# A change to a kernel

A Trainium2 kernel in raw Bass. Each change is traced through the code before it is run; then its result is given, and at the end why.

## The inputs

From the reference program:

~~~python
D_MODEL = 1024
BATCH = 1
SEQ = 256
DEPTH = 2
N_EVEN = (DEPTH + 1) // 2
N_ODD = DEPTH // 2
MEM_LEN = 256
NORM_EPS = 1e-6
MLA_HEADS = 8
MLA_NOPE = 64
MLA_ROPE = 32
MLA_QK = MLA_NOPE + MLA_ROPE
MLA_V = 64
MLA_Q_RANK = 384
MLA_KV_RANK = 256
ROPE_BASE = 10000.0
Q_BLOCK = 128
RW_HEADS = 8
RW_HEAD = 64
RW_DIM = RW_HEADS * RW_HEAD
RW_DECAY_LORA = 64
RW_AAA_LORA = 64
RW_GATE_LORA = 128
RW_LN_EPS = 64e-5
MLA_IN = MLA_Q_RANK + MLA_KV_RANK + MLA_ROPE
RW_IN = 3 * RW_DIM + RW_DECAY_LORA + RW_AAA_LORA + RW_GATE_LORA
EVEN_IN = MLA_IN + RW_IN
EVEN_MIX = MLA_HEADS * MLA_V + RW_DIM
SSM_INNER = 2 * D_MODEL
SSM_HEAD = 64
SSM_HEADS = SSM_INNER // SSM_HEAD
SSM_GROUPS = 4
SSM_STATE = 128
SSM_CONV = 4
SSM_CHUNK = 256
SSM_CONV_DIM = SSM_INNER + 2 * SSM_GROUPS * SSM_STATE
ODD_IN = SSM_INNER + SSM_CONV_DIM + SSM_HEADS
X_HEADS = 4
X_HEAD = 128
X_DIM = X_HEADS * X_HEAD
FFN_HIDDEN = -((-8 * D_MODEL) // (3 * 256)) * 256
EPS = 1e-6
CONV_WIDTH = 4
LRU_BLOCKS = 8
def setup_inputs(seed=0):
    out = dict(first_inputs(seed))
    for name, value in second_inputs(seed + 1).items():
        if name != "x":
            out[name + "_2"] = value
    return out
def setup_inputs(seed=0):
    import zlib
    import numpy as np
    out = dict(_drawn_inputs(seed))
    spreads = {}
    factors = {'mla_q_norm': 3.19,
     'mla_q_hnorm': 3.383,
     'mla_k_hnorm': 4.449,
     'xa_norm_x': 3.919,
     'xa_norm_mem': 2.769,
     'xa_q_hnorm': 3.499,
     'xa_k_hnorm': 3.944,
     'ln_mix_2': 2.69,
     'ln_ffn_2': 2.677,
     'e_lru_b_a_2': 8.0,
     'e_lru_b_i_2': 4.09,
     'e_q_norm_2': 8.0,
     'e_k_norm_2': 8.0,
     'e_sinks_2': 24.368,
     'o_out_norm_2': 21.594}
    for name, (base, spread) in spreads.items():
        noise = np.random.default_rng([zlib.crc32(name.encode()), seed]).standard_normal(out[name].shape)
        drawn = base * np.exp(spread * noise) if base else spread * noise
        out[name] = jnp.asarray(drawn.astype(out[name].dtype))
    for name, factor in factors.items():
        out[name] = (out[name] * factor).astype(out[name].dtype)
    return out
~~~

## The kernel

This version passes the check below. Parts that the changes do not touch are left out, as marked.

~~~python
from contextlib import ExitStack
import numpy as np
import concourse.bass as bass
from concourse import mybir
F32 = mybir.dt.float32
F32R = mybir.dt.float32r
I32 = mybir.dt.int32
U32 = mybir.dt.uint32
ALU = mybir.AluOpType
ACT = mybir.ActivationFunctionType
AX = mybir.AxisListType.X
P = 128
T = 256
TT = T // P
D = 1024
KD = D // P
# ... lines 17 to 56 left out
    at, where = 0, {}
# ... lines 58 to 75 left out
    at, where = 0, {}
# ... lines 77 to 89 left out
def laid_out_experts(inputs):
# ... lines 91 to 94 left out
    w = np.asarray(inputs["o_moe_w_down_2"][0]).reshape(8, 7, 2, 2, P, D)
# ... lines 96 to 105 left out
    def at(self):
        return self.sem, self.count
# ... lines 108 to 113 left out
def build(nc, a, out, stages=None):
    with ExitStack() as ctx:
        def new_semaphore(name):
# ... lines 117 to 120 left out
        h_sb = sb("h", TT * D)
# ... lines 122 to 137 left out
        ARENA = (27040 - SMALL - D // 2 - 8) // 8 * 8
        squares = sb("squares_of_h", D // 2)
        h_sums = sb("sums_of_h", 8)[:, 0:2 * TT].rearrange("p (t n) -> p t n", t=TT)
        arena_base = nc.sbuf_base
        arena = sb("arena", ARENA)
# ... lines 143 to 148 left out
        x_parts = (x_high, x_low)
        PIECES, PIECE = 6, 1024
        piece_ring = nc.alloc_sbuf_tensor_at("pieces_high", [P, PIECES * PIECE], F32R,
                                             offset=arena_base + 4 * (ARENA - KD * T - PIECES * PIECE))
        piece_turn, piece_free = [0], [None] * PIECES
# ... lines 154 to 172 left out
        def room(cols, dt=F32):
            ap = arena[:, top[0]:top[0] + cols]
            top[0] += cols
            assert top[0] <= ARENA, top[0]
            return ap if dt == F32 else ap.bitcast(dt)
# ... lines 178 to 188 left out
        def room3(n, m):
            return room(n * m).rearrange("p (n m) -> p n m", m=m)
        V, S, M, G = (Lane(new_semaphore, n) for n in ("vector", "scalar", "tensor", "gpsimd"))
        block = ctx.enter_context(nc.Block())
        waited = {}
        def unseen(eng, *marks):
            for m in marks:
                if isinstance(m, list):
                    yield from unseen(eng, *m)
                elif m is not None and m[1] > waited.get((eng.engine, m[0].name), 0):
                    waited[eng.engine, m[0].name] = m[1]
                    yield m
        def enter(stage, keep=0, tensor_too=True):
            before = [lane.at() for lane in (V, S, M, G) if lane.count]
            for lane in (V, S, M, G):
# ... lines 204 to 220 left out
            top[0] = keep
# ... lines 222 to 244 left out
        def pass_over_first_slot(loads):
            turn, used = slot_turn[0], 0
            while used < loads:
# ... lines 248 to 252 left out
                if s is slots[0]:
# ... lines 254 to 266 left out
        def transpose_tiles(src, n_k, ready, dst, gain=None, gain_ready=None):
            marks = []
            for k0 in range(0, n_k, 2):
# ... lines 270 to 281 left out
                if gain is None:
# ... lines 283 to 298 left out
            return V.at() if gain is not None else S.at()
        def transpose_split(src, n_k, ready, high, low, gain, gain_ready, between=None):
            for k0 in range(0, n_k, 2):
                ks = range(k0, min(k0 + 2, n_k))
                if between is not None and k0 == n_k // 2:
                    between()
                bank = take_bank()
                @block.tensor
                def _(pe):
                    for due in unseen(pe, bank.free, ready(k0) if callable(ready) else ready):
                        pe.wait_ge(*due)
                    for k in ks:
                        for t in range(TT):
                            at = (k - k0) * T + t * P
                            last = pe.transpose(bank.ap[:, at:at + P], src[:, t, k * P:(k + 1) * P], ident)
                    last.then_inc(*M.tick())
                turned = M.at()
                part = lambda k: bank.ap[:, (k - k0) * T:(k - k0 + 1) * T]
                @block.scalar
                def _(act):
                    for due in unseen(act, gain_ready):
                        act.wait_ge(*due)
                    act.wait_ge(*turned)
                    for k in ks:
                        if gain is None:
                            act.copy(high[:, k, :], part(k)).then_inc(*S.tick())
                        else:
                            act.activation(high[:, k, :], part(k), ACT.Identity, scale=gain[:, k:k + 1]).then_inc(*S.tick())
                rounded = S.at()
                @block.vector
                def _(dve):
                    for due in unseen(dve, gain_ready):
                        dve.wait_ge(*due)
                    dve.wait_ge(*rounded)
                    for k in ks:
                        rest = high[:, k, :].bitcast(F32)
                        if gain is None:
                            dve.tensor_tensor(low[:, k, :], part(k), rest, ALU.subtract).then_inc(*V.tick())
                        else:
                            dve.scalar_tensor_tensor(out=low[:, k, :], in0=part(k), scalar=gain[:, k:k + 1], in1=rest,
                                                     op0=ALU.mult, op1=ALU.subtract).then_inc(*V.tick())
                bank.free = V.at()
            return V.at()
        def reciprocal_root(x, n, ready):
            @block.gpsimd
            def _(pool):
                for due in unseen(pool, ready):
                    pool.wait_ge(*due)
                pool.tensor_tensor(x, x, const("minus_half")[:, 0:n], ALU.pow).then_inc(*G.tick())
            return G.at()
        def row_rstd(src, n, ready, eps=EPS):
# ... lines 350 to 366 left out
        def sum_squares(t, half):
            added = V.at()
            @block.scalar
            def _(act):
# ... lines 371 to 373 left out
                act.activation(squares[:], h[:, t, half * 512:(half + 1) * 512], ACT.Square, scale=D ** -0.5,
# ... lines 375 to 385 left out
        def scaled_h(scaled):
            rstd, have = rstd_of_h()
            marks = []
            @block.vector
            def _(dve):
                dve.wait_ge(*have)
                for half in range(2):
# ... lines 393 to 395 left out
                    marks.append(V.at())
            return lambda k0: marks[k0 // 4]
        def norm_rows(src, n, ready, eps=EPS):
# ... lines 399 to 407 left out
        def norm_turned(src, n, ready, dst, gain, gain_ready, early=None, between=None):
            if early is None:
# ... lines 410 to 417 left out
        def project(lhs, n_k, w, n_cols, ready, take, first_col=0, rows=P, loaded=None):
            chunk = 512 if n_k <= 8 else 256
            for c0 in range(0, n_cols, chunk):
                n = min(chunk, n_cols - c0)
                if loaded is None:
                    slot, view, _, landed = load_weights(w[:, first_col + c0:first_col + c0 + n], (rows, n_k, n))
                else:
                    slot, view, _, landed = loaded
                    view = view[:, :, c0:c0 + n]
                for t in range(TT):
# ... lines 428 to 437 left out
                    bank.free = take(bank.ap[:, 0:n], M.at(), t, c0, n)
        on_pool = [True]
        def split_piece(view, low_view, shape, landed, after=None):
            at = piece_turn[0] % PIECES
# ... lines 442 to 445 left out
            def _(act):
                for due in unseen(act, landed, piece_free[at], after):
# ... lines 448 to 450 left out
            def take_rest():
                if at % 2 or not on_pool[0]:
# ... lines 453 to 458 left out
                def _(pool):
                    pool.wait_ge(*rounded)
                    pool.tensor_tensor(low_view, view, high.bitcast(F32), ALU.subtract).then_inc(*G.tick())
                return G.at()
            return high, at, take_rest
        def run_ahead(i, count, split_one, split, parts_ready):
            if 0 <= i + PIECES - 1 < count and i + PIECES - 1 not in split:
                split_one(i + PIECES - 1)
            if 0 <= i + PIECES - 2 < count and i + PIECES - 2 not in parts_ready:
                parts_ready[i + PIECES - 2] = split[i + PIECES - 2][2]()
        def project_parts(lhs, n_k, w, n_cols, ready, take, first_col=0, after=None, during={}):
            rows = P
            chunk = 512 if n_k <= 8 else 256
            pieces, split, parts_ready = [], {}, {}
            for c0 in range(0, n_cols, chunk):
                n = min(chunk, n_cols - c0)
                each = max(1, PIECE // n)
                pieces += [(c0, n, k0, min(k0 + each, n_k)) for k0 in range(0, n_k, each)]
            slot_of_chunk = {}
            def split_one(i):
                c0, n, k0, k1 = pieces[i]
                if k0 == 0:
                    slot_of_chunk[c0] = load_weights(w[:, first_col + c0:first_col + c0 + n], (rows, n_k, n))
                _, view, low, landed = slot_of_chunk[c0]
                split[i] = split_piece(view[:, k0:k1, :], low[:, k0:k1, :], (rows, k1 - k0, n), landed, after)
# ... lines 484 to 491 stand in the diff
                run_ahead(i, len(pieces), split_one, split, parts_ready)
                if k0 == 0:
                    two = [take_bank() for _ in range(TT)]
                slot, _, low, _ = slot_of_chunk[c0]
                high, at, _ = split[i]
                @block.tensor
                def _(pe):
                    for due in unseen(pe, [b.free for b in two], ready, parts_ready[i]):
                        pe.wait_ge(*due)
                    for k in range(k0, k1):
                        for t in range(TT):
                            tok = slice(t * P, (t + 1) * P)
                            last = passes(pe, two[t].ap[:, 0:n], tuple(x[0:rows, k, tok] for x in lhs),
                                          (high[:, k - k0, :], low[:, k, :]), start=(k == 0), stop=(k == n_k - 1))
                    last.then_inc(*M.tick())
                piece_free[at] = slot.free = M.at()
                if k1 == n_k:
                    for t in range(TT):
                        two[t].free = take(two[t].ap[:, 0:n], slot.free, t, c0, n)
                if i in during:
                    during[i]()
# ... lines 513 to 516 left out
        def project_few(parts, n, ready, dst, turned_sb=None):
            slot, low, high, at, parts_ready = parts
            turned_sb = room(T) if turned_sb is None else turned_sb
            bank, bank2 = take_bank(), take_bank()
            @block.tensor
            def _(pe):
                for due in unseen(pe, bank.free, ready, parts_ready):
# ... lines 524 to 551 left out
        def copy_out(dst):
            def take(ps, mark, t, c0, n):
# ... lines 554 to 565 left out
            return take
# ... lines 567 to 573 left out
        def both():
            return [V.at(), S.at()]
# ... lines 576 to 614 left out
        def attention(q, k, v, heads, d, dv, scale, y, ready, mask=None, causal=False, sink=None):
# ... lines 616 to 639 left out
            def scores(i):
# ... lines 641 to 654 left out
                def _(dve):
                    for due in unseen(dve, have, weights.get(i - 2), sum_used.get(i - 4)):
                        dve.wait_ge(*due)
                    if mask is not None:
# ... lines 659 to 665 left out
                    if sink is not None:
# ... lines 667 to 672 left out
                def _(act):
# ... lines 674 to 678 left out
                    if sink is not None:
                        act.activation(sm["es"], sm["nm"], ACT.Exp, bias=sink[:, i:i + 1]).then_inc(*S.tick())
                weights[i] = S.at()
            def turn_weights(i):
# ... lines 683 to 685 left out
                def _(dve):
                    for due in unseen(dve, weights[i]):
                        dve.wait_ge(*due)
                    if sink is not None:
# ... lines 690 to 742 left out
        def paired_attention(qkv, H, KVH, N, scale, y, ready, mask, sink, during):
# ... lines 744 to 753 left out
            def _(pool):
                for due in unseen(pool, ready):
                    pool.wait_ge(*due)
                for t in range(TT):
                    pool.tensor_copy(twice[:, t].rearrange("p j (s n) -> p j s n", s=2),
                                     qkv[:, t, H * N:HK * N].rearrange("p (j n) -> p j n", n=N).unsqueeze(2).to_broadcast([P, KVH, 2, N])
                                     ).then_inc(*G.tick())
            doubled = G.at()
# ... lines 762 to 891 left out
            for n in range(pairs + 3):
# ... lines 893 to 900 left out
                if n < len(during):
                    during[n]()
            return V.at()
        def invert(groups, during={}):
# ... lines 905 to 918 left out
            for n, s in enumerate(LEVELS):
                for g in groups:
                    @block.gpsimd
                    def _(pool):
                        for due in unseen(pool, g["ready"], g.get("level_used")):
                            pool.wait_ge(*due)
                        pool.tensor_tensor(r4(g["NL"]), g["NT"], wide(const(f"level{s}")), ALU.mult).then_inc(*G.tick())
                    level = G.at()
# ... lines 927 to 944 left out
                    g["y_have"] = S.at()
                final = n == len(LEVELS) - 1
                for g in groups:
                    bz, bzt = take_bank(), take_bank()
                    @block.tensor
                    def _(pe):
                        for due in unseen(pe, bz.free, bzt.free, g["y_have"]):
# ... lines 952 to 970 left out
                if n in during:
                    during[n]()
        def mla_and_rwkv():
            QR, KVR, RO, NO, HD = 384, 256, 32, 64, 96
            H = 8
            RW = 512
            MI = QR + KVR + RO
            IN = MI + 3 * RW + 256
# ... lines 979 to 982 left out
            proj = room3(TT, IN)
            y = room3(TT, D)
            keep = top[0]
            def x_turned(first_piece):
                normed = norm_turned(h, D, dict(enumerate(x_landed)), x_parts, g_in, columns_landed, between=first_piece)
# ... lines 988 to 995 left out
            project_parts(x_parts, KD, a["ev_w_in"][0], IN, x_turned, copy_out(proj))
            have = both()
# ... lines 998 to 1012 left out
            mem_ready = memory_once()
            top[0] = keep
# ... lines 1015 to 1058 left out
            write_shift = rwkv_shift(proj[:, :, MI:IN], have)
            loaded, mu = rwkv_load(have, uq[0])
            top[0] = before_norms
            s1, s1_ready = norm_rows(proj[:, :, 0:QR], QR, have)
            s2, s2_ready = norm_rows(proj[:, :, QR:QR + KVR], KVR, have)
            n1 = transpose_tiles(s1, 3, s1_ready, cqT, g_q, params_landed)
            n2 = transpose_tiles(s2, 2, s2_ready, ckvT, g_kv, params_landed)
            shifted = write_shift(loaded[0], mu)
            project(cqT, 3, a["mla_w_uq"][0], H * HD, n1, copy_out(q), loaded=uq)
            q_have = both()
            uq[0].free = [uq[0].free, shifted]
# ... lines 1070 to 1072 left out
            project(ckvT, 2, a["mla_w_ukv"][0], H * 128, n2, copy_out(kv), loaded=ukv)
            kv_have = both()
            for half in range(2):
                product = memory_product(0, half, mem_ready[0], shifted)
# ... lines 1077 to 1082 left out
            def _(pool):
                for due in unseen(pool, kv_have):
                    pool.wait_ge(*due)
                for t in range(TT):
                    pool.tensor_copy(kh[t][:, :, 0:NO], kvh[t][:, :, 0:NO]).then_inc(*G.tick())
                    pool.tensor_copy(kh[t][:, :, NO:HD], proj[:, t, QR + KVR:MI].unsqueeze(1).to_broadcast([P, H, RO])
                                     ).then_inc(*G.tick())
            k_have = G.at()
# ... lines 1091 to 1093 left out
                for t in range(TT):
                    cos, sin = (x[:, t, :].unsqueeze(1).to_broadcast([P, H, 16]) for x in tables)
                    rotated = rotate(xh[t][:, :, NO:NO + 16], xh[t][:, :, NO + 16:HD], cos, sin, None,
                                     [done_q, done_k, rope_ready, V.at()], hs)
            top[0] = before_norms
# ... lines 1099 to 1114 stand in the diff
        def rwkv_load(have, shared):
            RW = 512
            par = Params("rwkv", by_sync=True)
            @block.sync
            def _(sp):
                for due in unseen(sp, have):
                    sp.wait_ge(*due)
            mu = par.load(shared.ap[:, SLOT - 3 * RW - 256:SLOT], a["rw_mu"][0].partition_broadcast(P))
            top[0] = ARENA - 3 * RW - 6 * RW
            w2a2 = room(RW)
            for j, n in enumerate(("rw_w2", "rw_a2")):
                par.load(w2a2[64 * j:64 * j + 64, :], a[n][0])
            g2 = par.load(room(RW), a["rw_g2"][0])
            names = ("rw_w0", "rw_a0", "rw_k_k", "rw_k_a", "rw_ln_g", "rw_ln_b")
            dead_rows = arena[:, top[0]:top[0] + 4 * RW]
            rows = {n: par.rows(a[n][0], RW) for n in names}
            r_k = par.rows(a["rw_r_k"][0].rearrange("h n -> (h n)"), RW)
            return (par, rows, r_k, w2a2, g2, dead_rows), mu
        def rwkv_shift(p, have):
            slot = take_slot()
            assert slot is memory_slot
# ... lines 1136 to 1154 left out
            def write(par, mu):
                @block.vector
                def _(dve):
                    for due in unseen(dve, (shift_sem, 64)):
                        dve.wait_ge(*due)
                    dve.wait_ge(*par.landed())
                    dve.wait_ge(*zeroed)
                    dve.tensor_tensor(prev, prev, p, ALU.subtract).then_inc(*V.tick())
                    dve.wait_ge(*V.at())
                    dve.tensor_tensor(prev, prev, mu.unsqueeze(1).to_broadcast([P, TT, wide]), ALU.mult).then_inc(*V.tick())
                    dve.wait_ge(*V.at())
# ... lines 1166 to 1172 stand in the diff
            shifted = None
            decay, lr, gate, kk = (room3(TT, RW) for _ in range(4))
            base = top[0]
            r, k, v = (p[:, :, i * RW:(i + 1) * RW] for i in range(3))
            lora = p[:, :, 3 * RW:]
            @block.scalar
            def _(act):
                for due in unseen(act, shifted):
                    act.wait_ge(*due)
                act.activation(lora[:, :, 0:64], lora[:, :, 0:64], ACT.Tanh).then_inc(*S.tick())
# ... lines 1183 to 1185 left out
            for j in range(2):
# ... lines 1187 to 1197 left out
                def _(dve):
                    for due in unseen(dve, shifted):
# ... lines 1200 to 1234 left out
            product = memory_half(0)
# ... lines 1236 to 1243 left out
            scratch = room3(TT, RW)
            by_head = lambda x: x.rearrange("p t (h n) -> p (t h) n", n=N)
            both_tiles = lambda x: x.unsqueeze(1).to_broadcast([P, TT, RW])
# ... lines 1247 to 1263 left out
            def _(dve):
                dve.tensor_scalar(scratch, lr, 1.0, None, ALU.subtract).then_inc(*V.tick())
                dve.wait_ge(*V.at())
                dve.tensor_tensor(scratch, scratch, both_tiles(rows["rw_k_a"]), ALU.mult).then_inc(*V.tick())
                dve.wait_ge(*V.at())
                dve.scalar_tensor_tensor(out=k, in0=scratch, scalar=1.0, in1=k, op0=ALU.add, op1=ALU.mult).then_inc(*V.tick())
            keys_have = V.at()
            top_now, top[0] = top[0], base + 7680
            bonus, rk = room(TT * H), room3(TT, RW)
            top[0] = top_now
            @block.gpsimd
            def _(pool):
                pool.wait_ge(*keys_have)
                pool.tensor_tensor(rk, r, k, ALU.mult).then_inc(*G.tick())
            unscaled_read = G.at()
            @block.gpsimd
            def _(pool):
                pool.wait_ge(*unscaled_read)
                pool.tensor_tensor(rk, rk, both_tiles(r_k), ALU.mult).then_inc(*G.tick())
            rk_have = G.at()
# ... lines 1284 to 1289 left out
            up, down = room3(TT, RW), room3(TT, RW)
# ... lines 1291 to 1365 left out
            idle = [None, None]
# ... lines 1367 to 1369 left out
            for t in range(TT):
                groups = [dict(work[g], mv=work[g]["TTm"].rearrange("p (h n) -> p h n", h=4)) for g in range(2)]
                copied = []
                def turn_pair(i):
# ... lines 1374 to 1384 left out
                    def _(act):
                        for due in unseen(act, turned, idle[0], idle[1], scaled):
# ... lines 1387 to 1390 left out
                def pair_scores(i):
# ... lines 1392 to 1403 left out
                    for g in range(2):
                        @block.vector
                        def _(dve):
                            for due in unseen(dve, have, idle[g]):
# ... lines 1408 to 1429 left out
                def sum_bonus():
                    @block.vector
                    def _(dve):
                        for due in unseen(dve, rk_have):
                            dve.wait_ge(*due)
                        dve.tensor_reduce(bonus, by_head(rk), AX, ALU.add).then_inc(*V.tick())
# ... lines 1436 to 1474 left out
                for g, w in enumerate(groups):
# ... lines 1476 to 1497 left out
                    idle[g] = M.at()
# ... lines 1499 to 1507 left out
                            dve.tensor_tensor(state[half[g], :].rearrange("p (h n) -> p h n", h=4),
                                              bank2.ap[half[g], 0:256].rearrange("p (h n) -> p h n", h=4),
                                              carry[half[g], :].unsqueeze(2).to_broadcast([N, 4, N]),
                                              ALU.mult).then_inc(*V.tick())
                        bank2.free = V.at()
# ... lines 1513 to 1518 stand in the diff
            yh = [y[:, t, :].rearrange("p (h n) -> p h n", n=N) for t in range(TT)]
            vh = [v[:, t, :].rearrange("p (h n) -> p h n", n=N) for t in range(TT)]
            sv = stats.rearrange("p (t h) -> p t h", t=TT)
            bv = bonus.rearrange("p (t h) -> p t h", t=TT)
            spare = kk
# ... lines 1524 to 1526 left out
            def _(dve):
                for due in unseen(dve, out_ready, idle[0], idle[1]):
# ... lines 1529 to 1535 left out
                    dve.tensor_tensor(yh[t], yh[t], wide(sv[:, t, :]), ALU.subtract).then_inc(*V.tick())
                dve.wait_ge(*V.at())
                dve.tensor_tensor(spare, y, y, ALU.mult).then_inc(*V.tick())
                dve.wait_ge(*V.at())
                for t in range(TT):
                    dve.tensor_reduce(sv[:, t, :], sh[t], AX, ALU.add).then_inc(*V.tick())
# ... lines 1542 to 1547 stand in the diff
                for t in range(TT):
                    dve.tensor_tensor(yh[t], yh[t], wide(sv[:, t, :]), ALU.mult).then_inc(*V.tick())
                    dve.tensor_tensor(sh[t], vh[t], wide(bv[:, t, :]), ALU.mult).then_inc(*V.tick())
                dve.wait_ge(*V.at())
                dve.tensor_tensor(y, y, both_tiles(rows["rw_ln_g"]), ALU.mult).then_inc(*V.tick())
                dve.tensor_tensor(spare, spare, both_tiles(rows["rw_ln_b"]), ALU.add).then_inc(*V.tick())
# ... lines 1554 to 1558 left out
        def project_turned(w, first_col, n_tiles, ready, take):
            behind = []
            for c0 in range(0, n_tiles, 4):
                slot, view, _, landed = load_weights(w[:, first_col + c0 * P:first_col + (c0 + 4) * P], (P, KD, 4 * P))
                for j in range(4):
# ... lines 1564 to 1573 left out
                    bank.free = take(c0 + j, bank.ap[:, 0:T], M.at())
# ... lines 1575 to 1580 left out
        def turned_parts(w, first_col, n_tiles):
            split, parts_ready, loaded = {}, {}, {}
            def split_one(i):
                c0, j = i // 4 * 4, i % 4
                if j == 0:
                    loaded[c0] = load_weights(w[:, first_col + c0 * P:first_col + (c0 + 4) * P], (P, KD, 4 * P))
                _, view, low, landed = loaded[c0]
                cols = slice(j * P, (j + 1) * P)
                split[i] = split_piece(view[:, :, cols], low[:, :, cols], (P, KD, P), landed)
            def early():
                for i in range(2):
                    split_one(i)
                for i in range(2):
                    parts_ready[i] = split[i][2]()
            def product(w, first_col, n_tiles, ready, take):
                behind = []
                for i in range(1 - PIECES, 0):
                    run_ahead(i, n_tiles, split_one, split, parts_ready)
                for i in range(n_tiles):
                    run_ahead(i, n_tiles, split_one, split, parts_ready)
                    slot, _, low, _ = loaded[i // 4 * 4]
                    high, at, _ = split[i]
# ... lines 1603 to 1605 left out
                    def _(pe):
                        for due in unseen(pe, bank.free, ready, parts_ready[i]):
# ... lines 1608 to 1613 left out
                    bank.free = take(i, bank.ap[:, 0:T], M.at())
# ... lines 1615 to 1621 left out
        def conv_project(w, first_col, n_tiles, taps, bias, params_ready, ready, func, finish, turned_by=project_turned):
# ... lines 1623 to 1625 left out
            def take(i, ps, mark):
                b = i % 4
                @block.vector
                def _(dve):
                    for due in unseen(dve, mark, params_ready, raw_free[b]):
                        dve.wait_ge(*due)
                    if bias is not None:
# ... lines 1633 to 1642 left out
                def squash(dst, after):
                    @block.scalar
                    def _(act):
                        for due in unseen(act, after):
# ... lines 1647 to 1655 left out
            turned_by(w, first_col, n_tiles, ready, take)
# ... lines 1657 to 1709 left out
        def mamba():
# ... lines 1711 to 1722 left out
            top[0] = keep = -(-top[0] // 8) * 8
# ... lines 1724 to 1749 left out
            split, parts_ready, loaded = {}, {}, {}
            def split_one(n):
                kind, i = items[n]
                at = (kind, i // 4)
                j = i % 4
                if at not in loaded:
                    if kind == "tile":
                        loaded[at] = load_weights(w_in[:, i * P:(i + 4) * P], (P, KD, 4 * P))
                    else:
                        loaded[at] = load_weights(w_out[i * P:(i + 4) * P, :], (P, 4, D))
                _, view, low_view, landed = loaded[at]
                if kind == "tile":
                    cols = slice(j * P, (j + 1) * P)
                    split[n] = split_piece(view[:, :, cols], low_view[:, :, cols], (P, KD, P), landed)
                else:
                    split[n] = split_piece(view[:, j:j + 1, :], low_view[:, j:j + 1, :], (P, 1, D), landed)
            few = []
            def early():
                few.append(split_few(w_in, INNER + CONV, NH))
                for n in range(2):
                    split_one(n)
                for n in range(2):
                    parts_ready[n] = split[n][2]()
            after_rooms, top[0] = top[0], keep
            normed = norm_turned(h, D, None, x_parts, g_in, params_landed, early)
            top[0] = after_rooms
            dt_have = project_few(few[0], NH, normed, dt, xdt[:, 0, 0:T])
            for n in range(1 - PIECES, 0):
                run_ahead(n, len(items), split_one, split, parts_ready)
            def tile_product(n, bank):
                i = items[n][1]
                j = i % 4
                slot, _, low_view, _ = loaded["tile", i // 4]
                piece, at, _ = split[n]
                @block.tensor
                def _(pe):
                    for due in unseen(pe, bank.free, normed, parts_ready[n]):
# ... lines 1787 to 1830 left out
            def scale_group(g, ready):
                turned = S.at()
                @block.gpsimd
                def _(pool):
# ... lines 1835 to 1837 left out
                    for t in range(TT):
                        part = by_head(xdt[:, t, g * 512:(g + 1) * 512])
                        pool.tensor_tensor(part, part, dt[:, t, 8 * g:8 * g + 8].unsqueeze(2).to_broadcast([P, 8, HDM]),
                                           ALU.mult).then_inc(*G.tick())
                scaled[g] = G.at()
# ... lines 1843 to 1881 left out
            def decays(p):
# ... lines 1883 to 1916 left out
                def _(pool):
# ... lines 1918 to 1920 left out
                    for e in range(2):
                        pool.tensor_tensor(seg[b][e], seg[b][e], cb[g % 2], ALU.mult).then_inc(*G.tick())
                seg_ready[p] = cb_free[g % 2] = G.at()
# ... lines 1924 to 1987 left out
            def group_root(g):
# ... lines 1989 to 2007 left out
                def _(pool):
                    pool.wait_ge(*mean)
                    pool.tensor_tensor(small_r[:, :, g], small_r[:, :, g], const("minus_half")[:, 0:TT], ALU.pow).then_inc(*G.tick())
                root[g] = G.at()
            front = fronts["cross1"] = cross_front(1)
            def out_product(n, k):
                g, j = k // 4, k % 4
                slot, _, low_view, _ = loaded["out", g]
                piece, at, _ = split[n]
                @block.tensor
                def _(pe):
                    for due in unseen(pe, [banks[m].free for m in range(4)], parts_ready[n], squared[k], parts_low[k]):
# ... lines 2020 to 2028 left out
                if j == 3:
                    have = M.at()
                    def add():
                        for half in range(2):
                            for t in range(TT):
# ... lines 2034 to 2041 left out
                                banks[m].free = front["added"][t, half] = V.at()
                        if g == GR - 1:
                            for t in range(TT):
                                front["square"](t, 0)
                            front["turn_half"](0)
                            front["turn_half"](1)
                            for t in range(TT):
                                front["square"](t, 1)
# ... lines 2050 to 2053 left out
            for n in range(24):
                run_ahead(n, len(items), split_one, split, parts_ready)
# ... lines 2056 to 2074 left out
            def consume(n):
                run_ahead(n, len(items), split_one, split, parts_ready)
# ... lines 2077 to 2109 left out
        def cumulate(x, n, ready, cumT=None):
            cum = room3(TT, n)
            cumT = room(T) if cumT is None else cumT
# ... lines 2113 to 2143 left out
        def cross(layer):
            H, N = 4, 128
            gq, gk = row_param("xa_q_hnorm", layer), row_param("xa_k_hnorm", layer)
            front = fronts[f"cross{layer}"]
            xT = front["xT"]
# ... lines 2149 to 2168 left out
            def take(ps, mark, t, c0, n):
# ... lines 2170 to 2184 left out
            assert top[0] <= front["at"], top[0]
            project(xT, KD, a["xa_wq"][layer], H * N, front["x_ready"], take)
            pass_over_first_slot(1)
            slot, wo, _, landed = load_weights(a["xa_wo"][layer], (P, H, D))
# ... lines 2189 to 2205 left out
            copied, weights, scales, turned_p, y_have = {}, {}, {}, {}, {}
# ... lines 2207 to 2288 left out
            def values(i):
# ... lines 2290 to 2304 left out
                bank.free = y_have[i] = V.at()
            summed = {}
            def output(i):
                @block.tensor
                def _(pe):
                    for due in unseen(pe, y_have[i], landed, [b.free for b in sums_of] if i == 0 else None):
# ... lines 2311 to 2325 left out
            front = fronts[f"ffn{layer}"] = ffn_front(f"ffn{layer}", ("ffn_norm", layer), ffn_src(layer))
            front["begin"](None)
            for half in range(2):
                for t in range(TT):
                    sums_of[t * 2 + half].free = front["add"](sums_of[t * 2 + half].ap, summed[t, half], t, half)
            for t in range(TT):
                front["square"](t, 0)
            front["turn_half"](0)
            front["turn_half"](1)
            for t in range(TT):
                front["square"](t, 1)
        def memory_once():
            mem = room3(TT, D)
            par = Params("mem")
            par.load(mem, a["mem"][0].rearrange("(t p) d -> p t d", p=P))
            rstd, have = row_rstd(mem, D, par.landed())
# ... lines 2342 to 2378 left out
        def memory_product(layer, half, ready, after):
            lhs = (xT, memT)[layer]
            slot, view, _, landed = load_weights(a["xa_wkv"][layer][:, half * 512:(half + 1) * 512], (P, KD, 512))
            def product(t):
                bank = take_bank()
                @block.tensor
                def _(pe):
                    for due in unseen(pe, bank.free, ready, landed):
                        pe.wait_ge(*due)
                    for k in range(KD):
                        last = pe.matmul(bank.ap, lhs[:, k, t * P:(t + 1) * P], view[:, k, :], start=(k == 0), stop=(k == KD - 1))
                    last.then_inc(*M.tick())
                slot.free = have = M.at()
                def take():
                    @block.scalar
                    def _(act):
                        for due in unseen(act, have, after):
                            act.wait_ge(*due)
                        act.copy(memory_kv[:, layer, t, half * 512:(half + 1) * 512], bank.ap).then_inc(*S.tick())
                    bank.free = S.at()
                return take
            return product
        F = 2816
        fronts = {}
# ... lines 2403 to 2413 left out
        def residual_sums():
# ... lines 2415 to 2423 left out
            def square(t, half):
                @block.scalar
                def _(act):
                    for due in unseen(act, S.at(), added[t, half]):
                        act.wait_ge(*due)
                    act.activation(squares[:], h[:, t, half * 512:(half + 1) * 512], ACT.Square, scale=D ** -0.5,
                                   accum_out=h_sums[:, t, half:half + 1]).then_inc(*S.tick())
            return added, add, square
        def cross_front(layer):
            g = column_param("xa_norm_x", layer)
            at = ARENA - 2 * KD * T - UNIT - KD * T
            xT = arena[:, at:at + KD * T].rearrange("p (k t) -> p k t", t=T)
            added, add, square = residual_sums()
            x_ready = []
            def turn_half(half):
                for k0 in range(half * 4, half * 4 + 4, 2):
                    bank = take_bank()
                    @block.tensor
                    def _(pe):
                        for due in unseen(pe, bank.free, [added[t, half] for t in range(TT)]):
                            pe.wait_ge(*due)
                        for k in (k0, k0 + 1):
                            for t in range(TT):
                                at = (k - k0) * T + t * P
                                last = pe.transpose(bank.ap[:, at:at + P], h[:, t, k * P:(k + 1) * P], ident)
                        last.then_inc(*M.tick())
                    turned = M.at()
                    part = lambda k: bank.ap[:, (k - k0) * T:(k - k0 + 1) * T]
                    if k0 % 4 == 0:
                        @block.scalar
                        def _(act):
                            act.wait_ge(*turned)
                            for k in (k0, k0 + 1):
                                act.activation(xT[:, k, :], part(k), ACT.Identity, scale=g[:, k:k + 1]).then_inc(*S.tick())
                        bank.free = S.at()
                    else:
                        @block.vector
                        def _(dve):
                            dve.wait_ge(*turned)
                            for k in (k0, k0 + 1):
                                dve.tensor_scalar(xT[:, k, :], part(k), g[:, k:k + 1], None, ALU.mult).then_inc(*V.tick())
                        bank.free = V.at()
                    x_ready.append(bank.free)
            return dict(at=at, xT=xT, x_ready=x_ready, added=added, add=add, square=square, turn_half=turn_half)
        def ffn_front(stage, gain, src):
# ... lines 2469 to 2474 left out
            up_landed = [new_semaphore(f"{stage}_up{b}_landed") for b in range(2)]
            up_high, up_low = (new_semaphore(f"{stage}_{n}_done") for n in ("up_high", "up_low"))
            slot = slots[0]
            x_ready = []
            def begin(after):
# ... lines 2480 to 2487 left out
                def _(act):
                    for due in unseen(act, after):
# ... lines 2490 to 2501 left out
            def turn_half(half):
                for k0 in range(half * 4, half * 4 + 4, 2):
# ... lines 2504 to 2532 left out
                    x_ready.append(V.at())
            def take_between(after):
                def take(ps, mark, t, c0, n):
                    half = c0 // 512
                    if t == 0 and half == 0:
                        begin(after)
                    free = add(ps, mark, t, half)
                    if half and t == 0:
                        turn_half(0)
                    if half and t == 1:
                        turn_half(1)
                    square(t, half)
                    return free
                return take
            return dict(high=high, xh=xh, xl=xl, up_landed=up_landed, up_high=up_high, up_low=up_low, x_ready=x_ready,
                        begin=begin, add=add, square=square, turn_half=turn_half, take_between=take_between)
        def swiglu(stage, src, n_pairs):
            front = fronts[stage]
            xh, xl, x_ready, up_landed, up_high, up_low = (
                front[n] for n in ("xh", "xl", "x_ready", "up_landed", "up_high", "up_low"))
# ... lines 2553 to 2557 left out
            high = [front["high"], split_room(f"{stage}_weights1_high", UNIT)]
            steps = 2 * n_pairs
            down_landed = [new_semaphore(f"{stage}_down{b}_landed") for b in range(2)]
            up_done, scaled_done, silu_done, product_done, hh_done, hl_done, down_done = (
                new_semaphore(f"{stage}_{n}_done") for n in ("up", "scaled", "silu", "product", "hidden_high", "hidden_low", "down"))
# ... lines 2563 to 2567 left out
            wg, wu, wd = ([cut(u, *part) for u in units] for part in ((0, 2048, 256), (2048, 4096, 256), (4096, 6144, D)))
            gate_w, up_w, down_w = ([(cut(high[b], *part), cut(low[b], *part)) for b in range(2)]
                                    for part in ((0, 2048, 256), (2048, 4096, 256), (4096, 6144, D)))
# ... lines 2571 to 2601 left out
            def _(pe):
                def up(i, first, j):
# ... lines 2604 to 2610 left out
                    for which, w in enumerate((gate_w, up_w)):
                        if j % 2 == 0:
                            pe.wait_ge(up_low, i * 4 + (j + which + 1))
                        for k in range(KD):
                            for due in unseen(pe, x_ready[k // 2]):
# ... lines 2616 to 2726 left out
        def experts_by_tile():
# ... lines 2728 to 2738 left out
            xh, xl = split_room("moe_rows_high", D), split_room("moe_rows_low", D)
# ... lines 2740 to 2749 left out
            silu, hid, y_sb = room(C), room(C), room(D)
            rows = room3(TT, D)
# ... lines 2752 to 2765 left out
            def _(dve):
                dve.wait_ge(*normed)
                dve.wait_ge(*par_row.landed())
                dve.tensor_tensor(rows, rows, g_row.unsqueeze(1).to_broadcast([P, TT, D]), ALU.mult).then_inc(*V.tick())
# ... lines 2770 to 2885 left out
                dve.tensor_reduce(token[:, 0:1], const("before"), AX, ALU.add).then_inc(*V.tick())
# ... lines 2887 to 3154 left out
            def _(pool):
                def released_after(n):
                    if n is not None:
# ... lines 3158 to 3182 left out
        def lru_and_window():
# ... lines 3184 to 3203 left out
            keep = top[0]
            normed = norm_turned(h, D, None, xT, g_in, params_landed, lambda: None)
# ... lines 3206 to 3214 left out
            qkv_have = both()
# ... lines 3216 to 3228 left out
            x_ready = S.at()
# ... lines 3230 to 3235 left out
            def take(i, ps, mark):
# ... lines 3237 to 3241 left out
            project_turned(a["e_w_in_2"][0], LW, NT4, normed, take)
            gate_ready = S.at()
            r, gi = room3(NT4, T), room3(NT4, T)
            for i in range(NT4):
                bank = take_bank()
                @block.tensor
                def _(pe):
                    for due in unseen(pe, bank.free, x_ready, qkv_have):
# ... lines 3250 to 3329 left out
            front = fronts["ffn2"] = ffn_front("ffn2", ("ln_ffn_2", 0), dense_src)
            project(yT, KD, a["e_w_out_2"][0], D, [turned, lru_ready],
                    front["take_between"]([turned, lru_ready, V.at(), M.at(), G.at()]))
        def deltanet():
# ... lines 3334 to 3349 left out
            keep = top[0]
# ... lines 3351 to 3353 left out
            split, parts_ready, loaded = {}, {}, {}
            def split_one(n):
                kind, i = items[n]
                at, j = (kind, i // 4), i % 4
                if at not in loaded:
                    w, c = {"tile": (w_in, 0), "gate": (w_in, 3 * W), "out": (w_out, 0)}[kind]
                    loaded[at] = load_weights(w[:, c + i // 4 * 512:c + i // 4 * 512 + 512], (P, KD, 512))
                _, view, low, landed = loaded[at]
                if kind == "tile":
                    cols = slice(j * P, (j + 1) * P)
                    split[n] = split_piece(view[:, :, cols], low[:, :, cols], (P, KD, P), landed)
                else:
                    ks = slice(2 * j, 2 * j + 2)
                    split[n] = split_piece(view[:, ks, :], low[:, ks, :], (P, 2, 512), landed)
            few = []
            def early():
                few.append(split_few(w_in, 4 * W, 2 * H))
                for n in range(2):
                    split_one(n)
                for n in range(2):
                    parts_ready[n] = split[n][2]()
            normed = norm_turned(h, D, None, x_parts, g_in, params_landed, early)
            top[0] = keep
# ... lines 3377 to 3379 left out
            for n in range(1 - PIECES, 0):
                run_ahead(n, len(items), split_one, split, parts_ready)
            def tile_product(i):
                slot, _, low, _ = loaded["tile", i // 4]
                high, at, _ = split[i]
# ... lines 3385 to 3387 left out
                def _(pe):
                    for due in unseen(pe, bank.free, normed, parts_ready[i]):
# ... lines 3390 to 3484 left out
            marks = {}
            def decays():
# ... lines 3487 to 3528 left out
                marks["rows"] = [have, rate]
# ... lines 3530 to 3535 left out
                marks["exp"] = S.at()
                yield
            steps = decays()
            for i in range(24 + 3):
                if i < 24:
                    run_ahead(i, len(items), split_one, split, parts_ready)
# ... lines 3542 to 3548 left out
            conv_have = both()
            def token_product(n, lhs, ready, take):
                kind, i = items[n]
                run_ahead(n, len(items), split_one, split, parts_ready)
                if i % 4 == 0:
                    marks["banks"] = [take_bank() for _ in range(TT)]
                two = marks["banks"]
                slot, _, low, _ = loaded[kind, i // 4]
                high, at, _ = split[n]
                @block.tensor
                def _(pe):
                    for due in unseen(pe, [b.free for b in two], ready, parts_ready[n]):
# ... lines 3561 to 3569 left out
                if i % 4 == 3:
                    for t in range(TT):
                        two[t].free = take(two[t].ap, have, t, i // 4 * 512, 512)
# ... lines 3573 to 3583 left out
            def _(pool):
                pool.wait_ge(*gate_have)
                for t in range(TT):
                    gt = gab[:, t, 0:W].rearrange("p (h n) -> p h n", n=N)
                    pool.tensor_tensor(gt, gt, g_out.unsqueeze(1).to_broadcast([P, H, N]), ALU.mult).then_inc(*G.tick())
# ... lines 3589 to 3601 left out
            idle = [conv_have, conv_have]
# ... lines 3603 to 3623 left out
            for t in range(TT):
                tok = slice(t * P, (t + 1) * P)
                groups = [dict(work[g], hs=range(4 * g, 4 * g + 4), cols=slice(4 * g * N, 4 * (g + 1) * N)) for g in range(2)]
                for g, w in enumerate(groups):
# ... lines 3628 to 3653 left out
                    def _(pool):
                        for due in unseen(pool, have, idle[g]):
                            pool.wait_ge(*due)
                        pool.tensor_tensor(r4(w["DS"]), r4(w["DT"]), const("before").unsqueeze(1).to_broadcast([P, 4, P]),
                                           ALU.mult).then_inc(*G.tick())
# ... lines 3659 to 3858 left out
~~~

## The check

Each version is built for the chip and then run in the instruction-level simulator with its race detector on. The run must end, and the outputs must be finite and agree with the reference within bounds. A version can fail by a data race, a semaphore race, a deadlock, NaN or inf, wrong values, a read of memory that it has not written, or a refusal by the build. The simulator fills memory that was never written with NaN and refuses most reads of bytes that still belong to an earlier tile.

## Change 1, to the kernel above

~~~diff
--- before.py
+++ after.py
@@ -484,8 +484,18 @@
             def first_piece():
                 split_one(0)
                 parts_ready[0] = split[0][2]()
+            def first_pieces(marks):
+                after.extend(marks)
+                for i in range(PIECES):
+                    split_one(i)
+                def rests():
+                    on_pool[0] = False
+                    for i in range(2):
+                        parts_ready[i] = split[i][2]()
+                    on_pool[0] = True
+                return rests
             if callable(ready):
-                ready = ready(first_piece)
+                ready = ready(first_piece if after is None else first_pieces)
             for i in range(1 - PIECES, 0):
                 run_ahead(i, len(pieces), split_one, split, parts_ready)
             for i, (c0, n, k0, k1) in enumerate(pieces):
@@ -1099,16 +1109,20 @@
             attention(lambda t, i: qh[t][:, i, :], lambda t, i: kh[t][:, i, :], lambda t, i: kvh[t][:, i, NO:128],
                       H, HD, 64, HD ** -0.5, lambda i: y[:, :, i * 64:(i + 1) * 64], rotated,
                       mask=const("causal"), causal=True)
-            rwkv(proj[:, :, MI:IN], y[:, :, RW:2 * RW], keep, loaded, lambda half: memory_product(1, half, mem_ready[1], shifted))
-            y_have = both()
-            turned = transpose_split(y, KD, y_have, *x_parts, None, None)
-            front = fronts["cross0"] = cross_front(0)
+            def turned(out_pieces):
+                rwkv(proj[:, :, MI:IN], y[:, :, RW:2 * RW], keep, loaded,
+                     lambda half: memory_product(1, half, mem_ready[1], shifted), out_pieces)
+                x_ready = transpose_split(y, KD, both(), *x_parts, None, None)
+                fronts["cross0"] = cross_front(0)
+                return x_ready
             def take(ps, mark, t, c0, n):
+                front = fronts["cross0"]
                 free = front["add"](ps, mark, t, c0 // 512)
                 if c0 == 0:
                     front["square"](t, 0)
                 return free
-            project_parts(x_parts, KD, a["ev_w_out"][0], D, turned, take, after=y_have, during={5: lambda: front["turn_half"](0)})
+            project_parts(x_parts, KD, a["ev_w_out"][0], D, turned, take, after=[], during={5: lambda: fronts["cross0"]["turn_half"](0)})
+            front = fronts["cross0"]
             front["turn_half"](1)
             for t in range(TT):
                 front["square"](t, 1)
@@ -1166,7 +1180,7 @@
                     dve.tensor_tensor(p, p, prev, ALU.add).then_inc(*V.tick())
                 return V.at()
             return write
-        def rwkv(p, y, keep, loaded, memory_half):
+        def rwkv(p, y, keep, loaded, memory_half, out_pieces):
             RW, H, N = 512, 8, 64
             enter("rwkv", keep)
             par, rows, r_k, w2a2, g2, dead_rows = loaded
@@ -1513,6 +1527,7 @@
                 if t == 0:
                     state_ready = V.at()
             out_ready = S.at()
+            rest_of_pieces = out_pieces([out_ready, idle[0], idle[1], V.at(), G.at()])
             product = memory_half(1)
             for t in range(TT):
                 product(t)()
@@ -1542,6 +1557,7 @@
                 dve.wait_ge(*V.at())
                 dve.tensor_scalar(stats, stats, 1.0 / N, 64e-5, ALU.mult, ALU.add).then_inc(*V.tick())
             root = reciprocal_root(stats, TT * H, V.at())
+            rest_of_pieces()
             @block.vector
             def _(dve):
                 dve.wait_ge(*root)
~~~

### Trace

1. Hunks in order.
 - `project_parts` gains `first_pieces(marks)`. It extends `after`, splits all six ring pieces, and returns `rests`, which takes the low parts of pieces 0 and 1 on the vector engine. It touches `piece_ring`, the weight slots and the scalar and vector counters.
 - `ready(...)` chooses `first_pieces` when `after` is not None.
 - In the MLA stage, `rwkv`, `transpose_split` and `cross_front(0)` move into `turned`. `take` and `during` fetch the front by key.
 - `rwkv` gains `out_pieces`, called after `out_ready` and before `memory_half(1)`.
 - `rest_of_pieces()` is called after `reciprocal_root` and before the last vector block.

2. Loop bookkeeping. For `ev_w_out`, n_k = 8 and n = 512, so `each = max(1, 1024 // 512)` is 2. There are four pieces per chunk and eight in all. `first_pieces` splits 0 to 5: pieces 0 to 3 from chunk 0, pieces 4 and 5 from chunk 512. Parts 0 and 1 are taken in `rests`. In `run_ahead`, i = -5 to -1 finds pieces 0 to 4 already split; the second test takes part 2 at i = -2 and part 3 at i = -1. At i = 0 piece 5 exists and part 4 is taken. At i = 1 piece 6 is split into ring place 0, behind `piece_free[0]`, which the trip i = 0 set. No index is skipped or doubled.

3. Names. Does `take` read `fronts["cross0"]` before it exists? `turned` stores it before returning, and products start afterwards. `during[5]` runs later still. The other caller, for `ev_w_in`, has `after=None` and still receives `first_piece`. The nested mark list in `after` is flattened by `unseen`. These close.

4. Place of the ring. Its offset is `ARENA - KD * T - PIECES * PIECE`, that is ARENA - 8192, with 6144 float32 columns, so it ends at ARENA - 2048. Each split here is a full 2 x 512 = 1024 columns, so six splits cover the whole ring. Previously these splits waited for `after=y_have`, taken after all of `rwkv`. Now `after` holds only `[out_ready, idle[0], idle[1], V.at(), G.at()]` as they stand before the normalisation.

5. Do the parameter rows still needed lie under the ring? `rwkv_load` starts at ARENA - 4608. `w2a2` is at -4608, `g2` at -4096, `rw_w0` at -3584, `rw_a0` at -3072, `rw_k_k` at -2560, `rw_k_a` at -2048, `rw_ln_g` at -1536, `rw_ln_b` at -1024 and `r_k` at -512. The closing reads use `rw_ln_g` and `rw_ln_b`, both above ARENA - 2048. Those rows are safe.

6. Does `bonus` lie under the ring? It is placed by `top[0] = base + 7680`, followed by `bonus, rk = room(TT * H), room3(TT, RW)`: 16 columns, then 1024.
 - `proj` takes 2 x (672 + 1792) = 4928 columns and `y` takes 2048, so `keep` is at least 6976.
 - Four rooms of 1024 follow, so `base` is at least 11072 and `bonus` starts at 18752 or higher.
 - ARENA is at most 27040 - 512 - 8 = 26520, less SMALL, so the ring starts at 18328 or lower.
 `bonus` therefore begins above the ring's start. Could it be beyond the end, at ARENA - 2048 or more? `bonus` and `rk` together are 1040 columns. From there they would reach into `rw_ln_g` at ARENA - 1536, which is still needed. So `bonus` is inside the six pieces whatever SMALL is.

7. When is `bonus` last read? `sum_bonus` writes it with `dve.tensor_reduce(bonus, by_head(rk), AX, ALU.add)`. It is read in the last vector block: `dve.tensor_tensor(sh[t], vh[t], wide(bv[:, t, :]), ALU.mult)`, after `dve.wait_ge(*root)`. `out_pieces` has been called long before. Its `V.at()` covers the write of `bonus` but no read in the later vector block. `rk` is dead by then; `bonus` is live. Nothing printed copies it elsewhere, and `bv` is a view of the same columns.

8. Is there an order between the scalar engine's ring writes and that read? For the write to come after the read, the scalar engine would need a vector mark from the last block; no such mark exists when the split is emitted. In the other direction, the vector queue meets `rest_of_pieces()` first, which concerns pieces 0 and 1 only. Pieces 2 to 5 have no vector consumer or wait before the `bonus` read. The memory product's scalar copies are not awaited there either.

9. Which piece holds `bonus`? Its offset from the ring start is at least 424 plus SMALL plus whatever precedes `proj`. SMALL is left out, so the piece cannot be named. If `rk` is to end before `w2a2` at ring column 3584, `bonus` starts at column 2544 or lower. With the constant tables filling around 2000 columns it is piece 2 (columns 2048 to 3071), where nothing orders write and read. Were it in piece 0 or 1, the vector wait on the rounding would order the overwrite before the read, and finite weight values would replace the bonus sums.

10. Weight slots. `split_one(0)` and `split_one(4)` each load a slot, and `memory_half(1)` then loads another through `load_weights`. `slot.free` for the two output chunks is set only when their matmuls are emitted, after `rwkv`. If the rotation returned to one of those slots, the DMA would carry no wait for their readers, and `take_rest` for parts 2 to 5 reads `view` later. The slot count is left out, so this stays an open hazard of the same unordered kind.

11. Engine legality. `rests` clears `on_pool[0]`, so both subtractions go to the vector engine on SBUF operands, then it restores the flag. Ring reuse with `piece_free` is intact. In `transpose_split` the source `y` is read against `both()` marks, taken after `rwkv` has been emitted. These places close.

12. Weighing. The overlap of the ring with `bonus` follows from printed sizes and is present on every schedule. Its likeliest form is a scalar write and a vector read of the same SBUF columns with no semaphore between them. The ordered variant would give wrong values instead. The slot hazard points to the unordered form too. The forecast is a data race, with wrong values second.

Verdict before the run: it fails with a data race (chance of passing: 7 in 100).

### Result

The version read memory that it had not written, or went out of bounds.

~~~text
RuntimeError: Attempt to read data for sbuf tensor arena (id: 15) accessed memory that's potentially conflicting with
  - pieces_high_52 (line 151, 
~~~

## Trying a fix

Steps 4 to 7 found this fault: the message, cut after "line 151,", names a read of `arena` inside `pieces_high_52`, the ring that `first_pieces` now fills early. `bonus` needs storage outside it. `squares` is idle there. If `stats`, whose room is unprinted, lies under the ring too, it would fail alike, so both move.

~~~diff
--- before.py
+++ after.py
@@ -1284,5 +1284,5 @@
             keys_have = V.at()
             top_now, top[0] = top[0], base + 7680
-            bonus, rk = room(TT * H), room3(TT, RW)
+            bonus, rk = squares[:, 0:TT * H], room3(TT, RW)
             top[0] = top_now
             @block.gpsimd
@@ -1534,4 +1534,5 @@
             yh = [y[:, t, :].rearrange("p (h n) -> p h n", n=N) for t in range(TT)]
             vh = [v[:, t, :].rearrange("p (h n) -> p h n", n=N) for t in range(TT)]
+            stats = squares[:, TT * H:2 * TT * H]
             sv = stats.rearrange("p (t h) -> p t h", t=TT)
             bv = bonus.rearrange("p (t h) -> p t h", t=TT)
~~~

The 32 columns used of the 512 in `squares` lie outside the arena. The next printed writes to them, by `square`, wait for `added` marks that come after the last vector reads. `rk` moves down 16 columns and is dead before the ring is filled. The remaining risks are another live room under the ring and the slot rotation of step 10, both resting on lines left out; a pass is somewhat more likely than not. Chance of passing: 66 in 100.

The patched version passed the check.

The run confirms that the patched version passes; it was not run on a chip. The patch cures the `bonus` overlap, keeps the early splits and adds no wait. It gives up 16 columns of `squares` for `bonus` and 16 for `stats`. "would fail alike" guesses at a left-out line. Neither hunk was run alone, and the cut message does not say whether the refused read was of `bonus` or of `stats`; for `bonus` the printed sizes prove the overlap. "`squares` is idle there" also rests on left-out lines, since only the printed uses could be checked. Another place for `bonus` might be a room of its own taken before `base`, if the rooms after it still fit.

## Why change 1 failed

The deciding rule comes from the stated check and the message: it refuses most reads through one tensor of bytes that another tensor has since taken, whether or not a semaphore orders the two. Before the change, `after=y_have` kept every split behind the last read of `bonus`. On a chip, whenever the split that covers `bonus` lands before that read, rounded weights would replace the bonus sums.

The trace in hindsight. Steps 4 to 7 found the buffer, overlap and live read. The wrong turn is in steps 9 and 12: "a scalar write and a vector read of the same SBUF columns with no semaphore between them" was taken as the first report, and the ordered variant was expected to give wrong values where this check refuses the read. The ring is a separate tensor made by `alloc_sbuf_tensor_at("pieces_high", ...)`, while `bv` was a view of `arena`. That allocation and the check's stated rule pointed to a refused read, yet no step weighed it.

Step 9 also assumed "constant tables filling around 2000 columns", a number with no printed source, and its bound from `w2a2` presumed that row still live. Steps 2 and 9 took a piece's number for its ring place. The place is `piece_turn[0] % PIECES`, and the product with `ev_w_in` has already split 20 pieces (five chunks of four). If the counter advances by one per split and nothing else used it, piece 0 of `ev_w_out` takes place 2, and piece 6 takes place 2 again. Columns 2048 to 3071 would then be written by piece 0, whose rounding the vector engine awaits before the `bonus` read, so step 9's claim that nothing orders them is unsupported. Naming the piece was unnecessary, because every place within the ring meets the same ownership check. The missing semaphore order may be real too, but the message does not show it.

Step 10's slot hazard was never established. The patched version leaves that loading order unchanged and passes with the race detector on, so the check found no such hazard there. The slot count is not printed, and no run on a chip was made.

To carry over. When a change moves writes into an overlaid ring earlier, list every value still read from the columns beneath it. If the ring and the value are separate tensors at one address, expect this checker to report another tensor's bytes, possibly ahead of a race.
